# A change to a kernel

A Trainium2 kernel in Tile. Each change is traced through the code before it is run; then its result is given, and at the end why.

## The inputs

From the reference program:

~~~python
D_MODEL = 2048
BATCH = 1
SEQ = 512
DEPTH = 2
D_MIX = D_MODEL
HEAD_DIM = 128
N_HEADS_A = 8
N_HEADS_B = 8
D_A = N_HEADS_A * HEAD_DIM
D_B = N_HEADS_B * HEAD_DIM
IDX_HEADS = 16
IDX_DIM = 64
TOPK_MAX = 256
Q_BLOCK = 128
RET_CHUNK = 128
N_BUCKETS = 32
MAX_EXACT = 16
MAX_DISTANCE = 128
ROPE_BASE = 10000.0
EPS = 1e-6
IN_SIZES = (D_A, HEAD_DIM, HEAD_DIM, D_A, IDX_HEADS * IDX_DIM, IDX_DIM, IDX_HEADS, D_B, D_B, D_B, D_B)
N_IN = 2 * D_A + 2 * HEAD_DIM + IDX_HEADS * IDX_DIM + IDX_DIM + IDX_HEADS + 4 * D_B
kernel_name = "hymba_dsa_retnet_hybrid"
_drawn_inputs = setup_inputs
def setup_inputs(seed: int = 0) -> dict:
    key = jax.random.key(seed)
    ks = jax.random.split(key, 12)
    f32 = jnp.float32
    x = jax.random.normal(ks[0], (BATCH, SEQ, D_MODEL), f32)
    c = jax.random.normal(ks[1], (BATCH, D_MODEL), f32)
    positions = jnp.broadcast_to(jnp.arange(SEQ, dtype=jnp.int32)[None, :], (BATCH, SEQ))
    rel_bias = 0.5 * jax.random.normal(ks[2], (N_BUCKETS, N_HEADS_A), f32)
    norm_gain = 1.0 + 0.05 * jax.random.normal(ks[3], (DEPTH, D_MODEL), f32)
    w_mod = 0.5 * D_MODEL ** -0.5 * jax.random.normal(ks[4], (DEPTH, D_MODEL, 3 * D_MODEL), f32)
    b_mod = 0.02 * jax.random.normal(ks[5], (DEPTH, 3 * D_MODEL), f32)
    w_in = D_MODEL ** -0.5 * jax.random.normal(ks[6], (DEPTH, D_MODEL, N_IN), f32)
    q_norm_gain = 1.0 + 0.05 * jax.random.normal(ks[7], (DEPTH, HEAD_DIM), f32)
    k_norm_gain = 1.0 + 0.05 * jax.random.normal(ks[8], (DEPTH, HEAD_DIM), f32)
    ret_norm_gain = 1.0 + 0.05 * jax.random.normal(ks[9], (DEPTH, D_B), f32)
    w_out = D_MIX ** -0.5 * jax.random.normal(ks[10], (DEPTH, D_MIX, D_MODEL), f32)
    return {"x": x, "c": c, "positions": positions, "rel_bias": rel_bias,
            "norm_gain": norm_gain, "w_mod": w_mod, "b_mod": b_mod, "w_in": w_in,
            "q_norm_gain": q_norm_gain, "k_norm_gain": k_norm_gain,
            "ret_norm_gain": ret_norm_gain, "w_out": w_out}
def setup_inputs(seed=0):
    import zlib
    import numpy as np
    out = dict(_drawn_inputs(seed))
    spreads = {}
    factors = {'rel_bias': 3.762,
     'norm_gain': 2.748,
     'b_mod': 2.718,
     'q_norm_gain': 8.0,
     'k_norm_gain': 8.0,
     'ret_norm_gain': 5.435}
    for name, (base, spread) in spreads.items():
        noise = np.random.default_rng([zlib.crc32(name.encode()), seed]).standard_normal(out[name].shape)
        drawn = base * np.exp(spread * noise) if base else spread * noise
        out[name] = __import__('jax').numpy.asarray(drawn.astype(out[name].dtype))
    for name, factor in factors.items():
        out[name] = (out[name] * factor).astype(out[name].dtype)
    return out
~~~

## The kernel

This version passes the check below. Parts that the changes do not touch are left out, as marked.

~~~python
import math
from collections import deque
from contextlib import ExitStack
import numpy as np
import concourse.bass as bass
import concourse.tile as tile
from concourse import mybir
from concourse._compat import with_exitstack
F32 = mybir.dt.float32
F32R = mybir.dt.float32r
BF = mybir.dt.bfloat16
I32 = mybir.dt.int32
AF = mybir.ActivationFunctionType
OP = mybir.AluOpType
PSUM = bass.MemoryType.PSUM
DRAM = bass.MemoryType.DRAM
AX = mybir.AxisListType
P = 128
T = 512
NB = T // P
D = 2048
KT = D // P
DEPTH = 2
HA = 8
HB = 8
N_IN = 7504
QA, KA, VA, GA, QI, KI, WI, QB, KB, VB, GB = (
    0, 1024, 1152, 1280, 2304, 3328, 3392, 3408, 4432, 5456, 6480)
EPS = 1e-6
NEG = -1e30
REPL = -3e38
TOPK = 128
GBUFS = 27
BUD = 4.0
MWBUFS = 6
BUD0 = 3.0
PERT = 5
MODN = {"Q3": 0, "Q2": 0, "VB": 0, "QK": 1, "QA": 1, "GA": 3, "GB": 3, "OUT": 3}
DEBUG = False
C_ID, C_CAUS, C_INV, C_THR, C_BLK, C_ONE, C_END = 0, 128, 256, 257, 258, 262, 390
def shape_constants():
# ... lines 42 to 51 left out
    cst[:, C_THR] = np.tile((np.array(thr, np.float64) - 0.5).astype(np.float32), 4)
# ... lines 53 to 62 left out
class Group:
    def __init__(self, W, cols, kper, kind, nt, act, evac, pool="pj", pre=None, post=None, name="", kr=(0, KT)):
        self.W, self.cols, self.kper, self.kind, self.nt = W, cols, kper, kind, nt
        self.act, self.evac, self.pool, self.pre, self.post, self.name = act, evac, pool, pre, post, name
        self.N = sum(w for _, w in cols)
        self.k0, self.k1 = kr
        self.nch = (self.k1 - self.k0) // kper
        self.ps = None
@with_exitstack
def hybrid_trunk(ctx, tc, x, c, positions, rel_bias, norm_gain, w_mod, b_mod, w_in,
                 q_norm_gain, k_norm_gain, ret_norm_gain, w_out, cst_d, dec_d, out):
    nc = tc.nc
    arena = ctx.enter_context(tc.tile_pool(name="arena", bufs=1))
    ring = ctx.enter_context(tc.tile_pool(name="ring", bufs=3))
    gen = ctx.enter_context(tc.tile_pool(name="gen", bufs=GBUFS))
    small = ctx.enter_context(tc.tile_pool(name="small", bufs=1))
    psum = ctx.enter_context(tc.tile_pool(name="psum", bufs=4, space=PSUM))
    dram = ctx.enter_context(tc.tile_pool(name="dram", bufs=1, space=DRAM))
    ctx.enter_context(tc.manual_schedule(engines={mybir.EngineType.Pool}))
    mm = nc.tensor.matmul
    act = nc.scalar.activation
    stt = nc.vector.scalar_tensor_tensor
    tt = nc.vector.tensor_tensor
    ts = nc.vector.tensor_scalar
    dma = nc.sync.dma_start
    def G(name, dt=F32):
        return gen.tile([P, T], dt, name=name, tag="g")
    def MW():
        return gen.tile([P, T], F32, name="mw", tag="mw", bufs=MWBUFS)
    def PX(name):
        return psum.tile([P, T], F32, name=name, tag="px")
    def A(i, name, dt=F32):
        return arena.tile([P, T], dt, name=name, tag=f"A{i}")
    def sm(name, n, tag=None, bufs=1, dt=F32):
        return small.tile([P, n], dt, name=name, tag=tag or name, bufs=bufs)
    def f(a):
        return a.bitcast(F32)
    def transposed(o, i, idn):
        nc.tensor.transpose(o, i, idn)
    cst = sm("cst", C_END)
    dma(cst, cst_d)
    ident = cst[:, C_ID:C_ID + P]
    caus = cst[:, C_CAUS:C_CAUS + P]
    ones = cst[:, C_ONE:C_ONE + P]
    eps = sm("eps", 1)
    nc.vector.memset(eps, EPS)
    zero = sm("zero", P)
    nc.vector.memset(zero, 0.0)
    xs_d = [dram.tile([KT, P, T], F32, name=f"xs{l}") for l in range(DEPTH)]
    bias_d = dram.tile([NB, P, HA, T], F32, name="bias_d")
    row2 = G("row2")
    dma(row2[0:16, :P], c[0].rearrange("(a b) -> a b", b=P))
    xt_in = {}
    def load_x(q):
        for j in range(NB):
            t = G("xin")
            dma(t, x[j * P:(j + 1) * P, q * T:(q + 1) * T])
            xt_in[j, q] = t
    load_x(0)
    dma(row2[16:32, :P], ret_norm_gain.rearrange("l (a b) -> (l a) b", b=P))
    dma(row2[32:34, :P], q_norm_gain)
    dma(row2[34:36, :P], k_norm_gain)
    load_x(1)
    pc = PX("pc")
    transposed(pc[:, :36], row2[:36, :P], ident[:36, :36])
    cs = sm("cs", KT)
    act(cs, pc[:, :KT], AF.Silu)
    par2 = sm("par2", 20)
    nc.vector.tensor_copy(par2, pc[:, 16:36])
    gqk = []
    for l in range(DEPTH):
        g = sm(f"gqk{l}", 1)
        ts(g, par2[:, 16 + l:17 + l], par2[:, 18 + l:19 + l], P ** -0.5, op0=OP.mult, op1=OP.mult)
        gqk.append(g)
    row1 = G("row1")
    par1 = sm("par1", P)
    def params_load():
        dma(row1[0:96, :P], b_mod.rearrange("l (a b) -> (l a) b", b=P))
        dma(row1[96:128, :P], norm_gain.rearrange("l (a b) -> (l a) b", b=P))
    def params():
        ps = PX("pp")
        transposed(ps[:, :P], row1[:, :P], ident)
        nc.vector.tensor_copy(par1, ps[:, :P])
    def bm(l, o, n):
        return par1[:, 48 * l + o:48 * l + o + n]
    def ng(l, o, n):
        return par1[:, 96 + KT * l + o:96 + KT * l + o + n]
    shiftT = [sm(f"shift{l}", KT) for l in range(DEPTH)]
    AT = [sm(f"A{l}", KT) for l in range(DEPTH)]
    gateT = [sm(f"gate{l}", KT) for l in range(DEPTH)]
    tasks = deque()
    flags = set()
    def spawn(g):
        tasks.append(g)
    def fill(budget):
        spent = 0.0
        for g in list(tasks):
            if spent >= budget:
                break
            while True:
                r = next(g, None)
                if r is None:
                    tasks.remove(g)
                    break
                cost, again = r
                spent += cost
                if not again or spent >= budget:
                    break
    def need(flag):
        n = 0
        while flag not in flags:
            n += 1
            assert n < 10000 and tasks, flag
            fill(1e9)
        if n:
            print("drained for", flag, n)
    NHALF = 6
    NS = 8 + 2 * NHALF
    stream = []
    wf, whl = {}, {}
    st = {"dma": 0, "split": 0, "i": 0}
    def load_chunk(i):
        g, ch = stream[i]
        t = ring.tile([P, 1024], F32, name="wf", tag="wf")
        v = t[:, :g.kper * g.N].rearrange("p (k n) -> p k n", n=g.N)
        o = 0
        for c0, w in g.cols:
            src = g.W[(g.k0 + ch * g.kper) * P:(g.k0 + (ch + 1) * g.kper) * P, c0:c0 + w]
            dma(v[:, :, o:o + w], src.rearrange("(k p) n -> p k n", p=P))
            o += w
        wf[i] = t
    def split_chunk(i):
        g, ch = stream[i]
        n = g.kper * g.N
        t = wf.pop(i)
        h = ring.tile([P, 1024], F32R, name="wh", tag="wh")
        lo = ring.tile([P, 1024], F32R, name="wl", tag="wl")
        act(h[:, :n], t[:, :n], AF.Copy)
        tt(lo[:, :n], t[:, :n], f(h[:, :n]), op=OP.subtract)
        whl[i] = (h, lo)
    def ahead(nd, ns):
        while st["dma"] < min(nd, len(stream)):
            load_chunk(st["dma"])
            st["dma"] += 1
        while st["split"] < min(ns, len(stream)):
            split_chunk(st["split"])
            st["split"] += 1
    def step(budget=3.0, modn=2):
        i = st["i"]
        st["i"] += 1
        g, ch = stream[i]
        first, last = ch == 0, ch == g.nch - 1
        if i < NS and g.name == "S" and ch < 7:
            mod0_loads(ch + 1)
        ahead(i + 5, i + 3)
        if g.pre:
            g.pre(ch)
        for _ in range(modn):
            next(modgen, None)
        if not last:
            fill(budget)
        if first:
            g.ps = [psum.tile([P, T], F32, name=f"pj{n}", tag=g.pool) for n in range(g.nt)]
        wh, wl = whl.pop(i)
        for n in range(g.nt):
            for kk in range(g.kper):
                k = g.k0 + ch * g.kper + kk
                ah, al = g.act(k)
                s0, s1 = k == g.k0, k == g.k1 - 1
                if g.kind == "t":
                    o = kk * g.N + n * P
                    mm(g.ps[n], wh[:, o:o + P], ah, start=s0, stop=False)
                    mm(g.ps[n], wh[:, o:o + P], al, start=False, stop=False)
                    mm(g.ps[n], wl[:, o:o + P], ah, start=False, stop=s1)
                else:
                    q = g.ps[n][:, :g.N]
                    o = kk * g.N
                    mm(q, ah[:, n * P:(n + 1) * P], wh[:, o:o + g.N], start=s0, stop=False)
                    mm(q, ah[:, n * P:(n + 1) * P], wl[:, o:o + g.N], start=False, stop=False)
                    mm(q, al[:, n * P:(n + 1) * P], wh[:, o:o + g.N], start=False, stop=s1)
            if last:
                g.evac(n, g.ps[n])
        if g.post:
            g.post(ch)
        if last:
            g.ps = None
            fill(budget)
            if DEBUG:
                print(i, g.name, [t.__name__ for t in tasks])
    def mod_finish(l, accs, dsts, ps=None):
        fresh = ps is None
        if fresh:
            ps = PX("pm")
        acc = accs[0]
        tt(acc, acc, accs[1], op=OP.add)
        for j in range(4):
            mm(ps[:, j:j + 1], acc[:, j * P:(j + 1) * P], ones[:, :1], start=fresh and j == 0, stop=j == 3,
               skip_group_check=True)
        for kind, col, j in dsts:
            n = 1 if len(dsts) == 4 else 4
            if kind == 0:
                tt(shiftT[l][:, col:col + n], ps[:, j:j + n], bm(l, col, n), op=OP.add)
            elif kind == 1:
                t = sm("mt", 4, bufs=2)
                tt(t[:, :n], ps[:, j:j + n], bm(l, KT + col, n), op=OP.add)
                stt(AT[l][:, col:col + n], t[:, :n], 1.0, ng(l, col, n), op0=OP.add, op1=OP.mult)
            else:
                tt(gateT[l][:, col:col + n], ps[:, j:j + n], bm(l, 2 * KT + col, n), op=OP.add)
    def mod_add(accs, w, rt):
        a = accs[rt % 2]
        if rt < 2:
            ts(a, w, cs[:, rt:rt + 1], None, op0=OP.mult)
        else:
            stt(a, w, cs[:, rt:rt + 1], a, op0=OP.mult, op1=OP.add)
    mod0 = {}
    def mod0_load(p, rt):
        w = MW()
        r = w_mod[0][rt * P:(rt + 1) * P, :]
        src = r[:, :2 * D].rearrange("p (s n) -> p s n", s=2)[:, :, 256 * p:256 * p + 256]
        dma(w.rearrange("p (s n) -> p s n", s=2), src)
        return w
    mod0_w = {}
    def mod0_loads(p, r0=0, r1=KT):
        for rt in range(r0, r1):
            mod0_w[p, rt] = mod0_load(p, rt)
    def mod0_adds(p):
        ps = PX("pm")
        accs = (G("macc"), G("macc"))
        n = 0
        for rt in range(KT):
            w = mod0_w.pop((p, rt))
            if rt % 3 == 2 and rt // 3 < PERT:
                for j in range(4):
                    mm(ps[:, j:j + 1], w[:, j * P:(j + 1) * P], cs[:, rt:rt + 1],
                       start=rt == 2 and j == 0, stop=False, skip_group_check=True)
                continue
            a = accs[n % 2]
            if n < 2:
                ts(a, w, cs[:, rt:rt + 1], None, op0=OP.mult)
            else:
                stt(a, w, cs[:, rt:rt + 1], a, op0=OP.mult, op1=OP.add)
            n += 1
        mod0[p] = (ps, accs)
    def mod0_end(p):
        ps, accs = mod0.pop(p)
        mod_finish(0, accs, [(0, 2 * p, 0), (0, 2 * p + 1, 1), (1, 2 * p, 2), (1, 2 * p + 1, 3)], ps)
    def mod_rest():
        blocks = [(0, b) for b in range(8, 12)] + [(1, b) for b in (0, 4, 1, 5, 2, 6, 3, 7, 8, 9, 10, 11)]
        seq = [(l, b, rt) for l, b in blocks for rt in range(KT)]
        tiles = {}
        AHEAD = 4
        def load(j):
            if j < len(seq):
                l, b, rt = seq[j]
                tiles[j] = MW()
                dma(tiles[j], w_mod[l][rt * P:(rt + 1) * P, 512 * b:512 * b + 512])
        for j in range(AHEAD):
            load(j)
        pend = None
        for j, (l, b, rt) in enumerate(seq):
            load(j + AHEAD)
            if rt == 0:
                acc = (G("macc"), G("macc"))
            mod_add(acc, tiles.pop(j), rt)
            if pend and rt == 3:
                mod_finish(*pend)
                pend = None
            if rt == KT - 1:
                pend = (l, acc, [(b // 4, 4 * (b % 4), 0)])
                flags.add(("mod", l, b // 4, b % 4))
            yield
        mod_finish(*pend)
        yield
    modgen = iter(())
    Hh, Hl = {}, {}
    def make_h(l, k, xt, rstd):
        u = G("u")
        stt(u, xt, AT[l][:, k:k + 1], rstd, op0=OP.mult, op1=OP.mult)
        hh = arena.tile([P, T], F32R, name="hh", tag=f"H{k}")
        hl = arena.tile([P, T], F32R, name="hl", tag=f"L{k}")
        act(hh, u, AF.Identity, bias=shiftT[l][:, k:k + 1])
        stt(hl, u, shiftT[l][:, k:k + 1], f(hh), op0=OP.add, op1=OP.subtract)
        Hh[k], Hl[k] = hh, hl
    def put_y(k, yt):
        hh = arena.tile([P, T], F32R, name="yh", tag=f"H{k}")
        hl = arena.tile([P, T], F32R, name="yl", tag=f"L{k}")
        act(hh, yt, AF.Copy)
        tt(hl, yt, f(hh), op=OP.subtract)
        Hh[k], Hl[k] = hh, hl
    def hact(k):
        return Hh[k], Hl[k]
    def add_sq(ssq, xt, k):
        if k == 0:
            act(ssq, xt, AF.Square)
        else:
            q = G("sq")
            act(q, xt, AF.Square)
            tt(ssq, ssq, q, op=OP.add)
    def make_rstd(ssq):
        pss = PX("prs")
        for j in range(NB):
            mm(pss[:, j:j + 1], ssq[:, j * P:(j + 1) * P], ones[:, :1], start=True, stop=True)
        r = sm("rcol", NB)
        act(r, pss[:, :NB], AF.Sqrt, bias=eps, scale=1.0 / D)
        nc.vector.reciprocal(r, r)
        pb = PX("prb")
        for j in range(NB):
            mm(pb[:, j * P:(j + 1) * P], r[:, j:j + 1].to_broadcast([P, P]), ident, start=True, stop=True)
        rs = G("rstd")
        act(rs, pb, AF.Copy)
        return rs
    X = {}
    state = {}
    def start_x():
        ssq = G("ssq")
        for k in range(KT):
            ps = PX("pxt")
            q, o = divmod(k, 4)
            for j in range(NB):
                transposed(ps[:, j * P:(j + 1) * P], xt_in[j, q][:, o * P:(o + 1) * P], ident)
            X[k] = A(k, "xT")
            act(X[k], ps, AF.Copy)
            add_sq(ssq, X[k], k)
        xt_in.clear()
        state["rstd"] = make_rstd(ssq)
    def make_h0(k):
        xr = G("xr0")
        nc.gpsimd.tensor_tensor(xr, X[k], state["rstd"], op=OP.mult)
        hv = G("hv")
        hh = arena.tile([P, T], F32R, name="hh", tag=f"H{k}")
        hl = arena.tile([P, T], F32R, name="hl", tag=f"L{k}")
        act(hh, xr, AF.Identity, bias=shiftT[0][:, k:k + 1], scale=AT[0][:, k:k + 1])
        act(hv, xr, AF.Identity, bias=shiftT[0][:, k:k + 1], scale=AT[0][:, k:k + 1])
        tt(hl, hv, f(hh), op=OP.subtract)
        Hh[k], Hl[k] = hh, hl
    def pre_l0(ch):
        mod0_end(ch)
        for k in (2 * ch, 2 * ch + 1):
            make_h0(k)
        if ch < 7:
            mod0_adds(ch + 1)
        if ch == 7:
            for k in range(KT):
                dma(xs_d[0][k], X[k])
            X.clear()
    def pre_l1(ch):
        if ch == 0:
            make_h(1, 0, X[0], state["rstd"])
            make_h(1, 1, X[1], state["rstd"])
        if ch < 7:
            for k in (2 * ch + 2, 2 * ch + 3):
                make_h(1, k, X[k], state["rstd"])
        if ch == 7:
            X.clear()
    tab = {}
    def rot_tables():
        pi_ = G("posi", I32)
        dma(pi_, bass.AP(tensor=positions.tensor, offset=positions.offset, ap=[[0, P], [1, T]]))
        pos = G("pos")
        nc.vector.tensor_copy(pos, pi_)
        tab["pos"] = pos
        flags.add("pos")
        yield 0.6, False
        ang, n, r = G("ang"), G("nn"), G("rr")
        ts(ang, pos, cst[:, C_INV:C_INV + 1], None, op0=OP.mult)
        magic = 12582912.0
        ts(n, ang, 1.0 / (2 * math.pi), magic, op0=OP.mult, op1=OP.add)
        ts(n, n, magic, None, op0=OP.subtract)
        c1 = 6.28125
        c2 = float(np.float32(2 * math.pi - c1))
        c2 = float(np.frombuffer((np.frombuffer(np.float32(c2).tobytes(), np.uint32) & np.uint32(0xFFFFF000)).tobytes(), np.float32)[0])
        c3 = 2 * math.pi - c1 - c2
        stt(r, n, -c1, ang, op0=OP.mult, op1=OP.add)
        yield 2.0, False
        stt(r, n, -c2, r, op0=OP.mult, op1=OP.add)
        stt(r, n, -c3, r, op0=OP.mult, op1=OP.add)
        lim = 3.1415925
        ts(ang, r, lim, -lim, op0=OP.min, op1=OP.max)
        sin = sm("sin", T)
        cos = sm("cos", T)
        act(sin[0:64], ang[0:64], AF.Sin, scale=-1.0)
        act(sin[64:128], ang[64:128], AF.Sin)
        yield 1.5, False
        ts(r, r, math.pi / 2, None, op0=OP.add)
        ts(n, r, math.pi, -2 * math.pi, op0=OP.is_gt, op1=OP.mult)
        tt(r, r, n, op=OP.add)
        ts(r, r, lim, -lim, op0=OP.min, op1=OP.max)
        act(cos, r, AF.Sin)
        tab["sin"], tab["cos"] = sin, cos
        flags.add("rot")
        yield 1.8, False
    def bias_tables():
        rb = sm("rb", 2 * HA)
        nc.vector.memset(rb[:, HA:], 0.0)
        for tl in range(4):
            dma(rb[32 * tl:32 * tl + 32, :HA], rel_bias)
            dma(rb[32 * tl + 1:32 * tl + 32, HA:], rel_bias[:31])
        top = sm("top", 1)
        dma(top, bass.AP(tensor=rel_bias.tensor, offset=rel_bias.offset + 31 * HA, ap=[[0, 16], [1, HA], [1, 1]]))
        ts(top, top, 0.5, None, op0=OP.mult)
        pos = tab["pos"]
        pt = sm("pt", P)
        p4 = pos.rearrange("p (m l) -> p l m", l=4)
        for tl in range(4):
            ts(pt[32 * tl:32 * tl + 32, :], p4[32 * tl:32 * tl + 32, tl, :],
               cst[32 * tl:32 * tl + 32, C_THR:C_THR + 1], None, op0=OP.subtract)
        bd = sm("bd", 32)
        tt(rb[:, :HA], rb[:, :HA], rb[:, HA:], op=OP.subtract)
        for tl in range(4):
            ts(bd[:, tl * HA:(tl + 1) * HA], rb[:, :HA], cst[:, C_BLK + tl:C_BLK + tl + 1], 0.5,
               op0=OP.mult, op1=OP.mult)
        parts = []
        for i in range(3):
            b = sm(f"bd{i}", 32, dt=BF)
            nc.vector.tensor_copy(b, bd)
            if i < 2:
                tt(bd, bd, b, op=OP.subtract)
            parts.append(b)
        yield 1.5, False
        def indicators(j, q):
            w = P * (j + 1)
            ind = []
            for i in range(2):
                t = gen.tile([P, 2 * T], BF, name="ind", tag="g")
                for u in range(2):
                    col = 32 * j + 4 * q + 2 * i + u
                    v = t[:, u * T:u * T + w]
                    act(v, pos[:, :w], AF.Sign, bias=pt[:, col:col + 1], scale=-1.0)
                    ind.append(v)
            return ind
        for j in range(NB):
            w = P * (j + 1)
            for q in range(8):
                ind = indicators(j, q)
                ps = PX("pb")
                for i in range(3):
                    for tau in range(4):
                        mm(ps[32 * tau:32 * tau + 32, :w], parts[i], ind[tau],
                           start=i == 0, stop=i == 2, tile_position=(0, 32 * tau))
                bt = G("bt")
                act(bt[:, :w], ps[:, :w], AF.Identity, bias=top)
                dma(bias_d[j].rearrange("(q r) h s -> q (r h) s", q=8)[q][:, :w], bt[:, :w])
                yield 0.0, False
        flags.add("bias")
    def layer(l):
        W_in, W_out = w_in[l], w_out[l]
        first = l == 0
        L = {}
        def evac_s(j, ps):
            if j == 0:
                L["VH"], L["VL"] = G("vah", F32R), G("val", F32R)
                L["KT"], L["KI2"] = G("ktok"), G("ki2")
                L["WI"] = sm("wi", NB * 16, bufs=1)
                L["ssk"] = sm("ssk", NB)
            s = slice(j * P, (j + 1) * P)
            act(L["KT"][:, s], ps[:, 0:P], AF.Copy)
            act(L["VH"][:, s], ps[:, P:2 * P], AF.Copy)
            nc.vector.tensor_copy(L["KI2"][:, j * P:j * P + 64], ps[:, 256:320])
            tt(L["VL"][:, s], ps[:, P:2 * P], f(L["VH"][:, s]), op=OP.subtract)
            nc.vector.tensor_copy(L["WI"][:, j * 16:(j + 1) * 16], ps[:, 320:336])
            nc.vector.tensor_copy(L["KI2"][:, j * P + 64:(j + 1) * P], L["KI2"][:, j * P:j * P + 64])
            if j == NB - 1:
                spawn(s_task())
        def s_task():
            ki2, kt, ssk = L["KI2"], L["KT"], L["ssk"]
            scr = G("scr")
            for j in range(NB):
                act(scr[:, :P], kt[:, j * P:(j + 1) * P], AF.Square, accum_out=ssk[:, j:j + 1])
            rk = sm("rk", NB)
            act(rk, ssk, AF.Sqrt, bias=eps, scale=1.0 / P)
            nc.vector.reciprocal(rk, rk)
# ... lines 534 to 558 left out
        SAB = {}
        def evac_qi(base):
            def ev(n, ps):
                nt = base + n
                sa = A(2 * nt, "sa", F32R)
                sb = A(2 * nt + 1, "sb", F32R)
                act(sa[0:64], ps[0:64], AF.Copy)
                act(sb[64:128], ps[64:128], AF.Copy)
                tt(sa[64:128], ps[0:64], f(sa[0:64]), op=OP.subtract)
                tt(sb[0:64], ps[64:128], f(sb[64:128]), op=OP.subtract)
                SAB[nt] = (sa, sb)
                spawn(idx_task(nt))
            return ev
# ... lines 572 to 611 left out
        def evac_vb(half):
            def ev(j, ps):
                m = sm("vm", 4, bufs=2)
                v4 = ps.rearrange("p (h e) -> p h e", e=P)
                nc.vector.tensor_reduce(m, v4, axis=AX.X, op=OP.add)
                ts(m, m, 1.0 / P, None, op0=OP.mult)
                t = G("vc")
                tt(t.rearrange("p (h e) -> p h e", e=P), v4,
                   m.unsqueeze(2).to_broadcast([P, 4, P]), op=OP.subtract)
                vc[half, j] = t
            return ev
        def evac_qk(g):
            got = {}
            def ev(n, ps):
                if n == 0 and first:
                    need("rot")
                if n == 0 and g == 0:
                    need(("idx", l))
                b = A(2 * n, "rb_")
                t = A(8 + 2 * g + n, "ra_") if 2 * g + n < 8 else G("ra_")
                act(b[0:64], ps[64:128], AF.Copy)
                act(b[64:128], ps[0:64], AF.Copy)
                tt(t, ps, tab["cos"], op=OP.mult)
                got[n] = (b, t)
                if n == 3:
                    spawn(rot_task(g, got))
# ... lines 638 to 654 left out
        def ret_task(h, q, k):
# ... lines 656 to 668 left out
            S = {}
            def scores(ps, o, j, c0):
                n = T - c0
                kb = slice(j * P, (j + 1) * P)
                dst = ps[:, o:o + n]
                mm(dst, kh[:, kb], qh[:, c0:], start=True, stop=False)
                mm(dst, kh[:, kb], ql[:, c0:], start=False, stop=False)
                mm(dst, kl[:, kb], qh[:, c0:], start=False, stop=True)
            def split(ps, d, width):
                s, sh, sl = G("s"), G("sh", F32R), G("sl", F32R)
                tt(s[:, :width], ps[:, :width], d[:, :width], op=OP.mult)
                act(sh[:, :width], s[:, :width], AF.Copy)
                tt(sl[:, :width], s[:, :width], f(sh[:, :width]), op=OP.subtract)
                return sh, sl
# ... lines 683 to 722 left out
        Y = {}
        def evac_qa(g):
            got = {}
            def ev(n, ps):
                h = 4 * g + n
                if n == 0:
                    need(("sc", l, HB - 1))
                qh = A(h, "qh", F32R)
                ql = A(4 + n, "ql", F32R) if g == 0 else G("ql", F32R)
                sq = G("qsq")
                act(qh, ps, AF.Copy)
                act(sq, ps, AF.Square)
                tt(ql, ps, f(qh), op=OP.subtract)
                got[n] = (qh, ql, sq)
                if n == 3:
                    spawn(rq_task(g, got))
# ... lines 739 to 755 left out
        def att_task(h, qh, ql, rq):
            bt = {}
            for key, js in (("a", (0, 1)), ("b", (2,)), ("c", (3,))):
                t = G("bias")
                o = 0
                for j in js:
                    w = P * (j + 1)
                    dma(t[:, o:o + w], bias_d[j][:, h, :w])
                    bt[j] = (t, o)
                    o += w
            yield 0.0, False
            while h > 0 and ("att1", l, h - 1) not in flags:
                yield 0.0, False
            Lt = {}
            def logits(ps, o, j):
                w = max(P * (j + 1), 256)
                qb = slice(j * P, (j + 1) * P)
                dst = ps[:, o:o + w]
                mm(dst, qh[:, qb], L["KH"][:, :w], start=True, stop=False)
                mm(dst, qh[:, qb], L["KL"][:, :w], start=False, stop=False)
                mm(dst, ql[:, qb], L["KH"][:, :w], start=False, stop=True)
            def soft(j, ps, o):
                t, bo = bt[j]
                w = P * (j + 1)
                v = t[:, bo:bo + w]
                mx, su = sm("mx", 1, bufs=6), sm("su", 1, bufs=6)
                stt(v, ps[:, o:o + w], rq[:, j:j + 1], v, op0=OP.mult, op1=OP.add)
                nc.vector.tensor_tensor_reduce(v, v, L["mask"][j][:, :w], scale=1.0, scalar=-3e38,
                                               op0=OP.add, op1=OP.max, accum_out=mx)
                ts(mx, mx, -1.0, None, op0=OP.mult)
                act(v, v, AF.Exp, bias=mx, accum_out=su)
                nc.vector.reciprocal(su, su)
                Lt[j] = (v, su)
            ps = PX("plg")
            logits(ps, 0, 0)
            logits(ps, 256, 1)
            ps2 = PX("plg")
            logits(ps2, 0, 2)
            soft(0, ps, 0)
            soft(1, ps, 256)
            soft(2, ps2, 0)
            yield 2.5, False
            ps = PX("plg")
            logits(ps, 0, 3)
            soft(3, ps, 0)
            flags.add(("att1", l, h))
            for j in range(NB):
                v, su = Lt[j]
                ts(v, v, su, None, op0=OP.mult)
            yield 2.2, False
            PT = {}
            for grp in ((0,), (1,), (2, 3)):
                ps = PX("ptr")
                hi, lo = G("pth", F32R), G("ptl", F32R)
                o = 0
                for kt_ in grp:
# ... lines 812 to 814 left out
                    for j in range(kt_, NB):
                        transposed(ps[:, o:o + P], Lt[j][0][:, kt_ * P:(kt_ + 1) * P], ident)
                        o += P
                for a, b in ((0, o),) if grp[0] < 2 else ((0, 256), (384, T)):
                    act(hi[:, a:b], ps[:, a:b], AF.Copy)
                    tt(lo[:, a:b], ps[:, a:b], f(hi[:, a:b]), op=OP.subtract)
                if grp[0] == 2:
                    act(hi[:, 256:384], zero, AF.Copy)
                    act(lo[:, 256:384], zero, AF.Copy)
            yield 1.6, False
            ps = PX("patt")
            for j in range(NB):
                hi, lo, o = PT[j]
                n = max(T - j * P, 256)
                vb = slice(j * P, (j + 1) * P)
                dst = ps[:, T - n:]
                mm(dst, L["VH"][:, vb], hi[:, o:o + n], start=j == 0, stop=False)
                mm(dst, L["VH"][:, vb], lo[:, o:o + n], start=False, stop=False)
                mm(dst, L["VL"][:, vb], hi[:, o:o + n], start=False, stop=j == NB - 1)
            y = A(h, "att")
            act(y, ps, AF.Copy)
# ... lines 836 to 838 left out
        def evac_g(base):
            def ev(n, ps):
                k = base + n
                need(("att", l, k) if k < 8 else ("ret", l, k - 8))
                s = G("silu")
                act(s, ps, AF.Silu)
                tt(Y[k], Y[k], s, op=OP.mult)
            return ev
        def post_last(ch):
            for k in (2 * ch, 2 * ch + 1) if ch < 6 else (12, 13, 14, 15) if ch == 7 else ():
                put_y(k, Y.pop(k))
        xr = {}
        ss = {}
        def pre_out(g):
            def pre(ch):
                if ch == 0:
                    for n in range(4):
                        t = G("xr")
                        dma(t, xs_d[l][4 * g + n])
                        xr[4 * g + n] = t
            return pre
        def evac_out(g):
            def ev(n, ps):
                k = 4 * g + n
                t = A(k, "xn") if first else G("xo")
                stt(t, ps, gateT[l][:, k:k + 1], xr.pop(k), op0=OP.mult, op1=OP.add)
                if first:
                    X[k] = t
                    if k == 0:
                        ss["t"] = G("ssq")
                    add_sq(ss["t"], t, k)
                    dma(xs_d[1][k], t)
                    if k == KT - 1:
                        state["rstd"] = make_rstd(ss["t"])
                else:
                    spawn(fin_task(k, t))
            return ev
        def fin_task(k, t):
            yield 0.0, False
            ps = PX("pfin")
            for j in range(NB):
                transposed(ps[:, j * P:(j + 1) * P], t[:, j * P:(j + 1) * P], ident)
            o = G("fin")
            act(o, ps, AF.Copy)
            dma(out.rearrange("(j p) d -> p j d", p=P)[:, :, k * P:(k + 1) * P],
                o.rearrange("p (j e) -> p j e", e=P))
            yield 0.0, False
        gs = []
        S = Group(W_in, [(KA, 256), (KI, 80)], 2, "tok", 4, hact, evac_s, pre=pre_l0 if first else pre_l1, name="S")
        part = {}
        def keep(key):
            def ev(n, ps):
                t = G("part")
                act(t, ps, AF.Copy)
                part[key, n] = t
            return ev
        def joined(keys, evac, base=0):
            def ev(n, ps):
                t = G("join")
                tt(t, ps, part.pop(keys[n]), op=OP.add)
                evac(base + n, t)
            return ev
        lo, hi = (0, KT // 2), (KT // 2, KT)
        if first:
            B = []
            for i in range(NHALF):
                cols = [(QI + 256 * i, 256)] if i < 4 else [(QB + P * (i - 4), P), (KB + P * (i - 4), P)]
                B.append(Group(W_in, cols, 4, "t", 2, hact, keep(i), pool="px", name="B", kr=lo))
            gs += [(S, 0), (S, 1), (B[0], 0), (S, 2), (S, 3), (B[0], 1), (B[1], 0), (B[1], 1), (S, 4),
                   (B[2], 0), (B[2], 1), (S, 5), (B[3], 0), (B[3], 1), (S, 6), (B[4], 0), (B[4], 1), (S, 7)]
            for i in range(5, NHALF):
                gs += [(B[i], 0), (B[i], 1)]
            seq = [Group(W_in, [(QI + 512 * i, 512)], 2, "t", 4, hact,
                         joined([(2 * i, 0), (2 * i, 1), (2 * i + 1, 0), (2 * i + 1, 1)], evac_qi(4 * i)),
                         name="Q3", kr=hi) for i in range(2)]
        else:
            seq = [S] + [Group(W_in, [(QI + 512 * g, 512)], 2, "t", 4, hact, evac_qi(4 * g), name="QI")
                         for g in range(2)]
        seq += [Group(W_in, [(VB + 512 * g, 512)], 2, "tok", 4, hact, evac_vb(g), name="VB") for g in range(2)]
        for g in range(4):
            cols = [(QB + 256 * g, 256), (KB + 256 * g, 256)]
            if first and g == 0:
                keys = [(4, 0), (5, 0), (4, 1), (5, 1)]
                seq.append(Group(W_in, cols, 2, "t", 4, hact, joined(keys, evac_qk(g)), name="QK", kr=hi))
            else:
                seq.append(Group(W_in, cols, 2, "t", 4, hact, evac_qk(g), name="QK"))
        seq += [Group(W_in, [(QA + 512 * g, 512)], 2, "t", 4, hact, evac_qa(g), name="QA") for g in range(2)]
        seq += [Group(W_in, [(GA + 512 * g, 512)], 2, "t", 4, hact, evac_g(4 * g), name="GA") for g in range(2)]
        seq += [Group(W_in, [(GB + 512 * g, 512)], 2, "t", 4, hact, evac_g(8 + 4 * g),
                      post=post_last if g == 1 else None, name="GB") for g in range(2)]
        seq += [Group(W_out, [(512 * g, 512)], 2, "t", 4, hact, evac_out(g), pre=pre_out(g), name="OUT")
                for g in range(4)]
        for g in seq:
            gs += [(g, ch) for ch in range(g.nch)]
        return gs
    load_x(2)
    load_x(3)
    params_load()
    mod0_loads(0)
    start_x()
    mod0_adds(0)
    params()
    spawn(rot_tables())
    spawn(bias_tables())
    n0 = None
    for l in range(DEPTH):
        gs = layer(l)
        stream.extend(gs)
        if l == 0:
            n0 = len(gs)
    for i in range(len(stream)):
        if i < NS:
            step(BUD0, 0)
            if i == NS - 1:
                modgen = mod_rest()
        else:
            step(BUD, MODN[stream[i][0].name] if i < n0 else 1)
    while tasks:
        fill(1e9)
_INS = ["x", "c", "positions", "rel_bias", "norm_gain", "w_mod", "b_mod", "w_in",
        "q_norm_gain", "k_norm_gain", "ret_norm_gain", "w_out"]
def kernel(**inputs):
    import concourse.bacc as _bacc
    from concourse.bass_utils import run_bass_kernel_spmd as _run
    nc = _bacc.Bacc("TRN2", target_bir_lowering=False, num_devices=1)
    arrays, args = {}, []
    host = {n: np.ascontiguousarray(inputs[n]) for n in _INS}
    host["x"] = host["x"].reshape(T, D)
    host["positions"] = host["positions"].reshape(T)
    host["const"], host["decay"] = shape_constants()
    for name in _INS + ["const", "decay"]:
        a = host[name]
        arrays[f"in_{name}_dram"] = a
        args.append(nc.dram_tensor(f"in_{name}_dram", a.shape, mybir.dt.from_np(a.dtype),
                                   kind="ExternalInput").ap())
    args.append(nc.dram_tensor("out_0_dram", (T, D), F32, kind="ExternalOutput").ap())
    with tile.TileContext(nc) as tc:
        hybrid_trunk(tc, *args)
    r = _run(nc, [arrays], core_ids=[0])
    return r.results[0]["out_0_dram"].reshape(1, T, D)
~~~

## The check

Each version is built for the chip and then run in the instruction-level simulator with its race detector on. The run must end, and the outputs must be finite and agree with the reference within bounds. A version can fail by a data race, a semaphore race, a deadlock, NaN or inf, wrong values, a read of memory that it has not written, or a refusal by the build. The simulator fills memory that was never written with NaN and refuses most reads of bytes that still belong to an earlier tile. Tile gives a tile its slot at its first write; tiles of one tag take their slots in the order in which the code first writes them, while other ready work may be reordered; a deadlock over slots is found when the kernel is built. The race detector takes semaphore waits and drains, with what follows from them, as order. Queue order serves between TensorE's matmuls and transposes, except in the row-tile case below; on another engine it does not order a compute instruction's write after an earlier compute instruction's read, whatever the distance. It also counts as data races, when nothing orders them, two engines on one PSUM bank and 32-partition quadrant, reads included; two matmuls from different row tiles of one tiling mode into one bank and quadrant; and two Pool instructions in which different Q7 cores both read or both write the same 16 partitions, the cores being counted from each operand's start partition. A wait on an engine's compute instruction covers its earlier compute instructions. Most reads of SBUF or PSUM bytes last written under another tensor's name are refused, padding included.

## Change 1, to the kernel above

~~~diff
--- before.py
+++ after.py
@@ -212,8 +212,6 @@
         st["i"] += 1
         g, ch = stream[i]
         first, last = ch == 0, ch == g.nch - 1
-        if i < NS and g.name == "S" and ch < 7:
-            mod0_loads(ch + 1)
         ahead(i + 5, i + 3)
         if g.pre:
             g.pre(ch)
@@ -221,6 +219,16 @@
             next(modgen, None)
         if not last:
             fill(budget)
+        chunk_mm(i)
+        if g.post:
+            g.post(ch)
+        if last:
+            fill(budget)
+            if DEBUG:
+                print(i, g.name, [t.__name__ for t in tasks])
+    def chunk_mm(i):
+        g, ch = stream[i]
+        first, last = ch == 0, ch == g.nch - 1
         if first:
             g.ps = [psum.tile([P, T], F32, name=f"pj{n}", tag=g.pool) for n in range(g.nt)]
         wh, wl = whl.pop(i)
@@ -242,32 +250,26 @@
                     mm(q, al[:, n * P:(n + 1) * P], wh[:, o:o + g.N], start=False, stop=s1)
             if last:
                 g.evac(n, g.ps[n])
-        if g.post:
-            g.post(ch)
         if last:
             g.ps = None
-            fill(budget)
-            if DEBUG:
-                print(i, g.name, [t.__name__ for t in tasks])
-    def mod_finish(l, accs, dsts, ps=None):
-        fresh = ps is None
-        if fresh:
-            ps = PX("pm")
+    def mod_sum(accs):
+        ps = PX("pm")
         acc = accs[0]
         tt(acc, acc, accs[1], op=OP.add)
         for j in range(4):
-            mm(ps[:, j:j + 1], acc[:, j * P:(j + 1) * P], ones[:, :1], start=fresh and j == 0, stop=j == 3,
-               skip_group_check=True)
-        for kind, col, j in dsts:
-            n = 1 if len(dsts) == 4 else 4
-            if kind == 0:
-                tt(shiftT[l][:, col:col + n], ps[:, j:j + n], bm(l, col, n), op=OP.add)
-            elif kind == 1:
-                t = sm("mt", 4, bufs=2)
-                tt(t[:, :n], ps[:, j:j + n], bm(l, KT + col, n), op=OP.add)
-                stt(AT[l][:, col:col + n], t[:, :n], 1.0, ng(l, col, n), op0=OP.add, op1=OP.mult)
-            else:
-                tt(gateT[l][:, col:col + n], ps[:, j:j + n], bm(l, 2 * KT + col, n), op=OP.add)
+            mm(ps[:, j:j + 1], acc[:, j * P:(j + 1) * P], ones[:, :1], start=True, stop=True)
+        return ps
+    def mod_put(l, ps, kind, col, j, n):
+        if kind == 0:
+            tt(shiftT[l][:, col:col + n], ps[:, j:j + n], bm(l, col, n), op=OP.add)
+        elif kind == 1:
+            t = sm("mt", 4, bufs=2)
+            tt(t[:, :n], ps[:, j:j + n], bm(l, KT + col, n), op=OP.add)
+            stt(AT[l][:, col:col + n], t[:, :n], 1.0, ng(l, col, n), op0=OP.add, op1=OP.mult)
+        else:
+            tt(gateT[l][:, col:col + n], ps[:, j:j + n], bm(l, 2 * KT + col, n), op=OP.add)
+    def mod_finish(l, accs, kind, col):
+        mod_put(l, mod_sum(accs), kind, col, 0, 4)
     def mod_add(accs, w, rt):
         a = accs[rt % 2]
         if rt < 2:
@@ -286,26 +288,10 @@
         for rt in range(r0, r1):
             mod0_w[p, rt] = mod0_load(p, rt)
     def mod0_adds(p):
-        ps = PX("pm")
-        accs = (G("macc"), G("macc"))
-        n = 0
+        accs = mod0[p] = (G("macc"), G("macc"))
         for rt in range(KT):
-            w = mod0_w.pop((p, rt))
-            if rt % 3 == 2 and rt // 3 < PERT:
-                for j in range(4):
-                    mm(ps[:, j:j + 1], w[:, j * P:(j + 1) * P], cs[:, rt:rt + 1],
-                       start=rt == 2 and j == 0, stop=False, skip_group_check=True)
-                continue
-            a = accs[n % 2]
-            if n < 2:
-                ts(a, w, cs[:, rt:rt + 1], None, op0=OP.mult)
-            else:
-                stt(a, w, cs[:, rt:rt + 1], a, op0=OP.mult, op1=OP.add)
-            n += 1
-        mod0[p] = (ps, accs)
-    def mod0_end(p):
-        ps, accs = mod0.pop(p)
-        mod_finish(0, accs, [(0, 2 * p, 0), (0, 2 * p + 1, 1), (1, 2 * p, 2), (1, 2 * p + 1, 3)], ps)
+            mod_add(accs, mod0_w.pop((p, rt)), rt)
+            yield
     def mod_rest():
         blocks = [(0, b) for b in range(8, 12)] + [(1, b) for b in (0, 4, 1, 5, 2, 6, 3, 7, 8, 9, 10, 11)]
         seq = [(l, b, rt) for l, b in blocks for rt in range(KT)]
@@ -328,7 +314,7 @@
                 mod_finish(*pend)
                 pend = None
             if rt == KT - 1:
-                pend = (l, acc, [(b // 4, 4 * (b % 4), 0)])
+                pend = (l, acc, b // 4, 4 * (b % 4))
                 flags.add(("mod", l, b // 4, b % 4))
             yield
         mod_finish(*pend)
@@ -385,9 +371,11 @@
             add_sq(ssq, X[k], k)
         xt_in.clear()
         state["rstd"] = make_rstd(ssq)
-    def make_h0(k):
+    def make_xr(k):
         xr = G("xr0")
         nc.gpsimd.tensor_tensor(xr, X[k], state["rstd"], op=OP.mult)
+        return xr
+    def make_h0(k, xr):
         hv = G("hv")
         hh = arena.tile([P, T], F32R, name="hh", tag=f"H{k}")
         hl = arena.tile([P, T], F32R, name="hl", tag=f"L{k}")
@@ -395,16 +383,55 @@
         act(hv, xr, AF.Identity, bias=shiftT[0][:, k:k + 1], scale=AT[0][:, k:k + 1])
         tt(hl, hv, f(hh), op=OP.subtract)
         Hh[k], Hl[k] = hh, hl
-    def pre_l0(ch):
-        mod0_end(ch)
-        for k in (2 * ch, 2 * ch + 1):
-            make_h0(k)
-        if ch < 7:
-            mod0_adds(ch + 1)
-        if ch == 7:
-            for k in range(KT):
-                dma(xs_d[0][k], X[k])
-            X.clear()
+    def start_mod():
+        load_x(2)
+        load_x(3)
+        params_load()
+        mod0_loads(0)
+        ahead(3, 0)
+        mod0_loads(1)
+        ahead(4, 0)
+        start_x()
+        for _ in mod0_adds(0):
+            pass
+        params()
+        ahead(5, 2)
+        i = 0
+        slots = [[i for i, (g, _) in enumerate(stream[:NS]) if g.name == "S"]][0]
+        xr = [make_xr(0), make_xr(1)]
+        for p in range(8):
+            end = slots[p + 1] if p < 7 else NS
+            ids = list(range(slots[p], end))
+            ag = mod0_adds(p + 1) if p < 7 else iter(())
+            def adds(n):
+                for _ in range(n):
+                    next(ag, None)
+            ps = mod_sum(mod0.pop(p))
+            adds(2)
+            mod_put(0, ps, 0, 2 * p, 0, 2)
+            mod_put(0, ps, 1, 2 * p, 2, 2)
+            make_h0(2 * p, xr[0])
+            adds(2)
+            make_h0(2 * p + 1, xr[1])
+            if p < 7:
+                xr = [make_xr(2 * p + 2), make_xr(2 * p + 3)]
+            adds(2)
+            if p + 2 < 8:
+                mod0_loads(p + 2, 0, 8)
+            fill(0.5)
+            for n, i in enumerate(ids):
+                ahead(i + 6, i + 3)
+                adds(2)
+                chunk_mm(i)
+                fill(0.5)
+            if p + 2 < 8:
+                mod0_loads(p + 2, 8, KT)
+            adds(KT)
+            fill(0.5)
+        for k in range(KT):
+            dma(xs_d[0][k], X[k])
+        X.clear()
+        st["i"] = NS
     def pre_l1(ch):
         if ch == 0:
             make_h(1, 0, X[0], state["rstd"])
@@ -884,7 +911,7 @@
                 o.rearrange("p (j e) -> p j e", e=P))
             yield 0.0, False
         gs = []
-        S = Group(W_in, [(KA, 256), (KI, 80)], 2, "tok", 4, hact, evac_s, pre=pre_l0 if first else pre_l1, name="S")
+        S = Group(W_in, [(KA, 256), (KI, 80)], 2, "tok", 4, hact, evac_s, pre=None if first else pre_l1, name="S")
         part = {}
         def keep(key):
             def ev(n, ps):
@@ -931,28 +958,19 @@
         for g in seq:
             gs += [(g, ch) for ch in range(g.nch)]
         return gs
-    load_x(2)
-    load_x(3)
-    params_load()
-    mod0_loads(0)
-    start_x()
-    mod0_adds(0)
-    params()
-    spawn(rot_tables())
-    spawn(bias_tables())
     n0 = None
     for l in range(DEPTH):
         gs = layer(l)
         stream.extend(gs)
         if l == 0:
             n0 = len(gs)
-    for i in range(len(stream)):
-        if i < NS:
-            step(BUD0, 0)
-            if i == NS - 1:
-                modgen = mod_rest()
-        else:
-            step(BUD, MODN[stream[i][0].name] if i < n0 else 1)
+    spawn(rot_tables())
+    spawn(bias_tables())
+    with tc.manual_schedule():
+        start_mod()
+    modgen = mod_rest()
+    for i in range(NS, len(stream)):
+        step(BUD, MODN[stream[i][0].name] if i < n0 else 1)
     while tasks:
         fill(1e9)
 _INS = ["x", "c", "positions", "rel_bias", "norm_gain", "w_mod", "b_mod", "w_in",
~~~

### Trace

1. The hunks in order.
 - `step` loses the `mod0_loads(ch + 1)` call, and its matmul part moves to `chunk_mm(i)`.
 - `mod_finish` splits into `mod_sum` (one `pm` bank, four one-column matmuls) and `mod_put`.
 - `mod0_adds` becomes a generator that sums all 16 tiles on VectorE; the PE part goes.
 - `mod_rest` gets the new tuple.
 - `make_h0` splits off `make_xr` (Pool).
 - `pre_l0` is replaced by `start_mod`, which touches tags `mw` (6 slots), `wf`/`wh`/`wl` (3 each), `g` (27) and `px`.
 - `S` has `pre=None` in layer 0.
 - The driver spawns the two table tasks first, runs `start_mod()` under `with tc.manual_schedule():`, then steps from `NS`.

2. Stream indices. `gs` places S at 0, 1, 3, 4, 8, 11, 14, 17, and NS = 8 + 12 = 20. `slots = [[...]][0]` is simply that list. For p=0 `ids` is [0], for p=1 [1, 2], for p=3 [4..7], for p=7 [17, 18, 19]. Every chunk 0..19 is multiplied once, and `st["i"] = NS` hands over correctly.

3. Does `chunk_mm` keep the accumulation? `first` allocates `g.ps`, `last` evacuates and clears it, as before. S holds four `pj` banks and an open B group holds two `px` banks, leaving two `px` for `pm` and `pb`. S chunk ch needs Hh[2ch] and Hh[2ch+1]; iteration p makes both before its ids. B chunk 0 reads k 0..3 at index 2 (p=1, k up to 3 made), and B[0] chunk 1 at index 5 reads k 4..7 (p=3 has made them). Closed.

4. `mod_sum`: four matmuls, each `start=True, stop=True`, into columns 0..3 of one bank. A later start clears has_written bits in the bank, not data, as the Trainium skill says on PSUM; no column is accumulated twice, so all four sums survive. `mod_put(0, ps, 0, 2 * p, 0, 2)` takes columns 0 and 1 to shift 2p and 2p+1, and the next call takes columns 2 and 3 to scale. That matches the old `dsts`. In `mod_rest`, `mod_finish(*pend)` gets (l, acc, kind, col), four values for four parameters.

5. `mod0_adds(p)`: `mod_add` uses rt<2 to initialise both accumulators. For p=0 the for-loop exhausts it; for p>0 `adds(KT)` exhausts it before the next `mod0.pop(p)`. All values are summed.

6. Is the `wh` ring too short? Before chunk i, `ahead(i + 6, i + 3)` has split up to i+2: i, i+1 and i+2 live, three slots. `wf` i+5 reuses the slot of i+2, released by the split in that same `ahead`; the load waits on SP while ACT and DVE split a chunk loaded earlier. No cycle arises from the rings alone.

7. Tag `g`: during `start_x` 16 `xin`, `row2`, `row1`, `ssq` and `sq` make about 20. Later come 12 `part`, two `macc`, two `xr0`, `rstd`, `pos` and rotation temporaries. In program order this stays near or below 27, and `mod_sum` frees the old `macc` pair before the lazily started generator takes a new one. No shortage is shown.

8. Now `mw`, six slots, numbered by first write. `mod0_loads(0)` writes #0..#15, `mod0_loads(1)` #16..#31, and `mod0_loads(2, 0, 8)` #32..#39, all through `dma = nc.sync.dma_start`. Tile #n needs #(n-6) released by its VectorE add. Formerly only Pool was fixed (`manual_schedule(engines={mybir.EngineType.Pool})`), so SP and VectorE work could be reordered. The new `tc.manual_schedule()` names no engine; read naturally, it fixes the written order on all of them.

9. SP order as written: x loads, `row1`, #0..#15, wf0..2, #16..#31, wf3, wf4, #32..#39, then whatever the first `fill(0.5)` issues. VectorE order: the `ssq` adds and the reciprocal of `start_x`, adds of #0..#15, the `par1` copy, `lo` of chunks 0 and 1, the `mod_sum` add, adds #16 and #17, puts and the first `hl`, adds #18 and #19, the second `hl`, adds #20 and #21, then the first `fill(0.5)`.

10. Does the early part run? #6..#15 wait for adds of #0..#9, whose inputs are ahead of them on SP. `start_x` needs only the x loads and the `cst` load, which precede `mod0_loads(0)`. wf0..2 follow #15. The first stretch moves.

11. What does that first fill issue? `tasks` holds `rot_tables` and then `bias_tables`. The first `next` on `rot_tables` emits `dma(pi_, ...)` on SP and `nc.vector.tensor_copy(pos, pi_)`, then yields 0.6, which ends the budget. So the copy sits on VectorE directly after the adds of #18..#21, and adds #22 and #23 come only afterwards, in `for n, i in enumerate(ids)`.

12. Can the `posi` DMA be reached? On SP it stands behind #16..#39. #28, which is tile (1, 12), needs a sixth-last slot: #22 released. Only #0..#21 are consumed ahead of the `pos` copy. So SP stops at #28, with wf3, wf4, #32..#39 and `posi` behind it. VectorE stops at `tensor_copy(pos, pi_)`, which waits for `posi`; the add of #22 is behind that copy. Each waits on the other.

13. Could another slot open? Six slots hold #22..#27, all unread; no other engine reads `mw` now that the PE portion is gone. The cycle is closed if SP and VectorE keep written order. It opens if the default of `manual_schedule()` leaves SP free, so that `posi` may overtake the `mw` loads; the argument's default is not printed.

14. Does the pattern recur? `bias_tables` later loads `rb` and `top` on SP behind `mod0_loads(p + 2, ...)`, whose first tiles wait for adds of tile set p+1, while VectorE's `tt(rb...)` stands before those adds. The same kind of cycle follows, so the first is no isolated accident.

15. Other places: `make_xr` on Pool reads X and `rstd`, both written in `start_x`, all SBUF, legal. The `xs_d[0]` stores come after every X read in the block and before `X.clear()`. No unwritten read or wrong value was found. Left-out lines of `s_task` do not bear on this.

16. Weighing: the single fault is a slot cycle between SP and VectorE at the first `fill(0.5)` of p=0, certain when both follow written order and detectable at build time. The forecast is a deadlock; the remaining doubt is which engines the bare `manual_schedule()` covers.

Verdict before the run: it deadlocks (chance of passing: 24 in 100).

### Result

The version deadlocked.

~~~text
DeadlockException: Deadlock detected!
Tile mw_206 (needed by I-207, InstDMACopy from kernel.py::284) is waiting for a slot of tag 'mw' (without tag= or offset=, a tile's tag is its name) of pool 'gen' (bufs=6); all of that tag's slots are held by mw_194, mw_196, mw_198, mw_200, mw_202, mw_204.
If the tiles on a line above must be live at the same time, raise bufs= for their tag or give some of them another tag.
  line 993, in kernel: with tile.TileContext(nc) as tc:
~~~

## Trying a fix

Step 12 found it: mw_206, written by I-207, fits its #28, and mw_194 to mw_204 its #22 to #27, all six bufs. SP must be free to let `posi` overtake; naming the other engines keeps their written order, which the change wants.

~~~diff
--- before.py
+++ after.py
@@ -967,5 +967,6 @@
     spawn(rot_tables())
     spawn(bias_tables())
-    with tc.manual_schedule():
+    with tc.manual_schedule(engines={mybir.EngineType.PE, mybir.EngineType.Activation,
+                                     mybir.EngineType.DVE, mybir.EngineType.Pool}):
         start_mod()
     modgen = mod_rest()
~~~

With SP free, `posi`, `rb`, `top` and the `wf` loads can pass a waiting `mw` load, so VectorE reaches the add that releases its slot. Tags `mw` and `wf` are written only by SP; the other tags fit in written order, with about 23 of 27 `g` slots counted late, before what `s_task` adds. Risks are the engine names other than Pool, which are not printed, the nesting of the two schedules, and a `g` shortage in left-out lines. Chance of passing: 77 in 100.

The patched version passed the check.

The run confirms that taking SP out of the fixed order removes the deadlock; the patched version was not run on a chip. It does not show what the bare call covered beyond that, nor that all four named engines need naming. The patch cures the fault for the check and keeps the rest of the change. It gives up the written order on SP, so DMA placement returns to the scheduler.

## Why change 1 failed

The deciding rule is borne out by the runs, since the argument's default is not printed: the bare `tc.manual_schedule()` holds SP to its written order too, so a DMA written behind a load that waits for a slot cannot pass it. Before the change `manual_schedule(engines={mybir.EngineType.Pool})` fixed Pool alone, and SP and VectorE work could be reordered around a waiting `mw` load.

On a chip. The build stops while the instructions are being ordered, so no program exists and nothing reaches a chip.

The trace in hindsight. Step 12 decided it, and with one order per engine its count holds: six slots and the 22 adds written before the copy let #0..#27 start, so #28 is the first to block.

The doubt in steps 13 and 16 is settled as far as SP goes: under the bare `manual_schedule()` SP may not slip past the blocked load, and with SP left out of the set the version passes. That the bare call keeps one order per engine, rather than one order over all, is likely but not shown; one order over all would already stop at #6, whose load is written before the add of #0.

Step 14's second cycle, at `bias_tables`, was not reached by the failing build. In the patched version the loads of `rb` and `top` may pass a waiting `mw` load, so it does not arise.

To carry over. When a change fixes the written order both on the engine that issues the loads and on the engine that frees their slots, count for each pool tag how many loads are written before the consumers that free their slots. Then check that no DMA behind a blocked load feeds work standing ahead of those consumers.
